# A change to a kernel

A Trainium2 kernel in raw Bass. Each change is traced through the code before it is run; then its result is given, and at the end why.

## The inputs

From the reference program:

~~~python
D_MODEL = 1024
BATCH = 1
SEQ = 256
DEPTH = 2
DEC_BATCH = 1
DEC_SEQ = 64
PAST_LEN = 256
CHUNK = 64
EPS = 1e-6
F32 = jnp.float32
D_RNN = 512
RNN_BLOCKS = 8
RNN_BLOCK = D_RNN // RNN_BLOCKS
CONV_W = 4
LRU_C = 8.0
D_POOL = 512
POOL_WINDOWS = (2, 4, 8, 16)
POOL_GROUPS = 4
POOL_GROUP = D_POOL // POOL_GROUPS
POOL_HIST = 15
N_HEADS = 8
HEAD_DIM = 64
ROT_DIM = HEAD_DIM // 4
ROPE_THETA = 500000.0
D_ATT = N_HEADS * 2 * HEAD_DIM
Q_BLOCK = 128
N_BRANCH = 3
IN_COLS = 2 * D_RNN + D_POOL + 3 * D_ATT + N_BRANCH * D_MODEL
PEER_HEADS = 8
D_KEY = 256
N_KEYS = 128
N_EXPERTS = N_KEYS * N_KEYS
PEER_TOPK = 16
PEER_BLOCK = 256
kernel_name = 'hybrid_rglru_pool_diffattn_peer_stream_step'
~~~

The reference program's inputs, by name, type and shape:

~~~text
x_prompt: float32 [1, 256, 1024]
x_sample: float32 [1, 64, 1024]
cache_k: float32 [2, 1, 256, 8, 2, 64]
cache_v: float32 [2, 1, 256, 8, 128]
state_conv: float32 [2, 1, 3, 512]
state_lru: float32 [2, 1, 512]
state_pool: float32 [2, 1, 15, 512]
norm1_g: float32 [2, 1024]
w_in: float32 [2, 1024, 7680]
conv_w: float32 [2, 4, 512]
conv_b: float32 [2, 512]
lru_wa: float32 [2, 8, 64, 64]
lru_ba: float32 [2, 512]
lru_wx: float32 [2, 8, 64, 64]
lru_bx: float32 [2, 512]
lru_L: float32 [2, 512]
pool_w: float32 [2, 4, 128, 128]
pool_scale: float32 [2, 512]
lam_q1: float32 [2, 64]
lam_k1: float32 [2, 64]
lam_q2: float32 [2, 64]
lam_k2: float32 [2, 64]
subln_g: float32 [2, 128]
proj_a: float32 [2, 512, 1024]
proj_b: float32 [2, 512, 1024]
proj_c: float32 [2, 1024, 1024]
w_out: float32 [2, 1024, 1024]
norm2_g: float32 [2, 1024]
peer_wq: float32 [2, 1024, 2048]
peer_subkeys: float32 [2, 2, 128, 128]
peer_u: float32 [2, 16384, 1024]
peer_v: float32 [2, 16384, 1024]
final_g: float32 [1024]
~~~

## The kernel

This version passes the check below. Parts that the changes do not touch are left out, as marked.

~~~python
from contextlib import ExitStack
import numpy as np
import concourse.bass as bass
from concourse import mybir
F32 = mybir.dt.float32
U32 = mybir.dt.uint32
ALU = mybir.AluOpType
ACT = mybir.ActivationFunctionType
AX_X = mybir.AxisListType.X
P = 128
DEPTH, D_MODEL, SEQ, DEC_SEQ, PAST = 2, 1024, 256, 64, 256
TOK = SEQ + DEC_SEQ
TILES = 3
TOKD = TILES * P
KC = D_MODEL // P
D_RNN = D_POOL = 512
RC = D_RNN // P
CONV_W, POOL_HIST, CHUNK = 4, 15, 64
HEADS, HD = 8, 64
HW = 2 * HD
ROT = HD // 8
N_BRANCH = 3
COL_Q = 2 * D_RNN + D_POOL
COL_G = COL_Q + 3 * HEADS * HW
PH, NK, TOPK = 8, 128, 16
N_EXPERTS = NK * NK
EPS = 1e-6
LRU_C = 8.0
FAR = -1e30
LOW = -3e38
SCALE = HD ** -0.5
CONV_HIST = CONV_W - 1
XA_S = CONV_HIST + SEQ
XA_W = XA_S + CONV_HIST + DEC_SEQ
XC_W = XA_W - CONV_HIST
XQ_S = POOL_HIST + SEQ
XQ_W = XQ_S + POOL_HIST + DEC_SEQ
ROW = dict(conv_state=0, pool_state=3, lru_state=18, conv_w=19, conv_b=23, lru_ba=24, lru_bx=25,
           lru_L=26, pool_scale=27)
NROW = 28
ST_CP, ST_PP, ST_CS, ST_PS, ST_LP, ST_LS = 0, 3, 18, 21, 36, 37
UNIT = 256
SLOTS = 5
HB = D_RNN // UNIT
GB = D_MODEL // UNIT
GROUP = 4
ROW_UV = 2 * D_MODEL
PICKS_T = (TOPK, TOPK, TOPK // 2)
ORDER = [(0, h) for h in range(PH)] + [(1, 0), (1, 1)]\
    + [x for h in range(PH - 2) for x in ((2, h), (1, h + 2))] + [(2, PH - 2), (2, PH - 1)]
UNITS = len(ORDER)
STEPS = [(n, g) for n, (t, _) in enumerate(ORDER) for g in range(PICKS_T[t] // GROUP)]
GROUPS = len(STEPS)
PICKS = GROUPS * GROUP
DONE_T = [GROUP * (1 + max(s for s, (n, _) in enumerate(STEPS) if ORDER[n][0] == t)) for t in range(TILES)]
BEGIN_T = [min(s for s, (n, _) in enumerate(STEPS) if ORDER[n][0] == t) for t in range(TILES)]
JOIN = [0] * 10 + [84, 160]
SLOT_OF, PREV, NTH = [], [], []
# ... lines 59 to 65 left out
RING_USES = [SLOT_OF.count(r) for r in range(len(JOIN))]
N_DG = 8
ACC = (0, 0, 4)
FF_UNITS = ((0, 0), (0, 1), (2, 0), (2, 1), (1, 0), (1, 1))
FF_SLOT = (0, 2, 3, 4, 1, 0)
FF_NTH = (0, 0, 0, 0, 0, 1)
FF_USES = [2, 1, 1, 1, 1]
BEFORE_REST = [FF_USES[i] + GB for i in range(SLOTS)]
BEFORE_Q = [BEFORE_REST[i] + 2 for i in range(2)]
SLOT_USES = [BEFORE_Q[i] + PH // 2 for i in range(2)] + BEFORE_REST[2:]
CHUNKS = 2 * KC
KEPT = 2
BLOCK_OF = [KC - KEPT + i if i < KEPT else i - KEPT for i in range(KC)]
REST = TOK - P
CHUNK_W = ((0, 1, 3), (2, 4))
AHEAD = 3
OUT_STEP = CHUNKS - 2
TURN_STEP = OUT_STEP + GB + 2
Q_STEP = TURN_STEP + 2
Q_BLOCKS = 2 * PH
TURNS = 2
TURN_BANK = ((2, 2, 2), (2, 4, 6))
class Signal:
    def __init__(self, sem, per_layer, unit=1, start=0):
        self.sem, self.per_layer, self.unit, self.start = sem, per_layer, unit, start
    def at(self, l, n):
        return self.sem, (l * self.per_layer + n) * self.unit + self.start
def build(nc, x_prompt, x_sample, cache_v, state_conv, state_lru, state_pool,
# ... lines 94 to 101 left out
    with ctx:
        def sb(name, shape, dt=F32):
            return ctx.enter_context(nc.sbuf_tensor(name, shape, dt))
        started = []
        def signal(name, per_layer, unit=1, start=0):
            s = Signal(ctx.enter_context(nc.semaphore(name)), per_layer, unit, start)
            if start:
                started.append(s)
            return s
        def landing(name, per_layer):
            return signal(name, per_layer, 16)
# ... lines 113 to 115 left out
            def cut(*shape, at=None):
                n = int(np.prod(shape))
                a = used[0] if at is None else at
                assert a + n <= size, (name, a, n)
                used[0] = a + n
                v = t[:, a:a + n]
                names = "abc"[:len(shape)]
                if len(shape) > 1:
                    v = v.rearrange(f"p ({' '.join(names)}) -> p {' '.join(names)}",
                                    **{names[i]: shape[i] for i in range(len(shape))})
                return v
            return cut
        X = sb("X", [P, TILES, D_MODEL])
        HT = sb("HT", [P, KC, TOKD])
        GC = sb("GC", [P, ROW_UV])
        G = GC[:, 0:D_MODEL]
        def two(a):
            return a.rearrange("p (k n) -> p k n", k=2)
        cut = parts("YT_SALL", 16 * TOK)
        YT = cut(16, TOK)
        SALL12 = cut(2, 2 * PH, NK, at=0)
        SHIFT = cut(D_MODEL)
        W = sb("W", [P, SLOTS, KC, UNIT])
        W2 = [W[:, i].rearrange("p c n -> p (c n)").rearrange("p (k c n) -> p k c n", k=2, c=KC) for i in range(SLOTS)]
        WH = [W2[i][:, k] for i in (0, 1, 3) for k in range(2)]
        cut = parts("WQKV_E", 2 * KC * 3 * HW)
        WQKV = cut(2, KC * 3 * HW)
        WQKV = [WQKV[:, i, :].rearrange("p (c n) -> p c n", c=KC) for i in range(2)]
        SALL0 = cut(2 * PH, NK, at=0)
        HN0 = cut(D_MODEL)
        STG = cut(2, NK)
        STG2 = cut(2, NK)
        CAND = cut(TOPK, TOPK)
        CAND2 = cut(TOPK, TOPK)
        UVX = cut(ROW_UV)
        cut = parts("MIX_RINGS", 8 * ROW_UV)
        MIX = cut(8, ROW_UV)
        HN = [HN0, MIX[:, 0, 0:D_MODEL], MIX[:, 0, D_MODEL:ROW_UV]]
        WF = [W[:, i].rearrange("p c n -> p (c n)") for i in range(SLOTS)]
        UV = [MIX[:, i, :] for i in range(1, 5)] + [UVX] + [MIX[:, i, :] for i in (5, 6, 7)] + [WF[i] for i in (2, 4, 3, 1)]
        OUTW = [two(x).rearrange("p k (c n) -> p k c n", c=KC) for x in (MIX[:, 1, :], MIX[:, 2, :], UVX, MIX[:, 0, :])]
        WQ012 = [MIX[:, i, :].rearrange("p (k c n) -> p k c n", k=2, c=KC) for i in (5, 6, 7)]
        XA = cut(RC, XA_W, at=0)
        XC = cut(RC, XC_W)
        RG = cut(RC, XC_W)
        IG = cut(RC, XC_W)
        DEC = cut(RC, XC_W)
        XQ = cut(RC, XQ_W)
        S1 = cut(RC, XQ_W)
        S2 = cut(RC, XQ_W)
        OALL = cut(TILES, HEADS, HW)
        ZH = cut(2, 2, 3 * HW)
        ZH = [ZH[:, i] for i in range(2)]
        ZS = cut(2, 3 * HW)
        SUMS = [(S1, S2)[c % 2][:, c, :] for c in range(RC)]
        POOL_PARTS = ((POOL_HIST, SEQ, 0), (XQ_S + POOL_HIST, DEC_SEQ, SEQ))
        MT = cut(KC, 2 * P, at=0)
        SGA = cut(2, N_BRANCH, UNIT, at=3 * ROW_UV)
        M0 = cut(D_MODEL, at=4 * ROW_UV)
        MT0 = cut(KC, P)
        QT = cut(TOKD, at=0)
        KT = cut(TOKD)
        PR = [cut(2, P), cut(2, 2 * P), cut(2, PAST + DEC_SEQ)]
        PC = [cut(P), cut(2 * P), cut(3 * P)]
        PTA = cut(3 * P)
        PTB = cut(3 * CHUNK)
        SQ = cut(TILES, HW)
        rows = cut(D_RNN, at=10672)
        SKR = cut(2, NK)
        LAMV = cut(4, HD)
        POOLW = cut(RC, P)
        PT = sb("PT", [P, RC, NROW])
        nsp = sb("nsp", [P, RC])
        spt = sb("spt", [P, 3, RC])
        SKT = sb("SKT", [P, 2, NK])
        BDA = sb("BDA", [P, RC, P])
        BDX = sb("BDX", [P, RC, P])
        SO = sb("SO", [P, RC, P])
        SOT = sb("SOT", [P, D_RNN])
        LD = sb("LD", [P, 2])
        LE = sb("LE", [P, 2])
        neg_lam = sb("neg_lam", [P, 1])
        LCON = sb("LCON", [P, 3])
        SUBG = sb("SUBG", [P, 1])
        QS = sb("QS", [P, 2, TOKD])
# ... lines 201 to 204 left out
        ROTT = sb("ROTT", [P, TILES, 2, 2 * ROT])
        PINV = sb("PINV", [P, 4, TOK])
# ... lines 207 to 212 left out
        CKV = GC[:, D_MODEL:ROW_UV].rearrange("p (i a t e) -> p i a t e", i=2, a=2, t=2)
        CK = [CKV[:, i, 0].rearrange("p t e -> p (t e)") for i in range(2)]
        CV = [CKV[:, i, 1] for i in range(2)]
        DG = GC[:, D_MODEL:D_MODEL + N_DG * CHUNK].rearrange("p (n c) -> p n c", n=N_DG)
        SG = sb("SG", [P, N_BRANCH, REST])
        HOT = sb("HOT", [P, 2, TOPK * TOPK])
# ... lines 219 to 223 left out
        MX = sb("MX", [P, 2, TOPK])
        IX = sb("IX", [P, 2, TOPK], U32)
        IXF = sb("IXF", [P, 2, TOPK])
        BS = sb("BS", [P, TOPK])
        BC = sb("BC", [P, TOPK], U32)
        CI = sb("CI", [P, 2, TOPK], U32)
        CIF = sb("CIF", [P, 2, TOPK])
        I12 = sb("I12", [P, 2, TOPK])
        IDF = sb("IDF", [P, TOPK])
        IDX = sb("IDX", [P, 2, TOPK], U32)
        BSM = sb("BSM", [P, TOPK])
        GEX = sb("GEX", [P, 2, TOPK])
        GSM = sb("GSM", [P, 2])
        GRC = sb("GRC", [P, 1])
        GATE = sb("GATE", [P, TOPK])
        AV = sb("AV", [P, GROUP])
        GV = sb("GV", [P, GROUP])
        WV = sb("WV", [P, GROUP])
        ps = ctx.enter_context(nc.psum_tensor("ps", [P, 8 * 512], F32))
        def bank(i, a=0, b=512):
            return ps[:, i * 512 + a:i * 512 + b]
        setup = signal("setup", 0)
        loaded_x = landing("loaded_x", 0)
# ... lines 247 to 318 left out
        mb_ev = signal("mb_ev", CHUNKS)
        mt_ready = signal("mt_ready", 1)
        xb_ev = signal("xb_ev", GB)
        x_done = signal("x_done", 2)
        ss_ready = signal("ss_ready", 1)
        wq012_in = [landing(f"wq012_in{i}", 1) for i in range(AHEAD)]
        wqh_in = landing("wqh_in", 2 * (PH - AHEAD))
        wqh_used = signal("wqh_used", PH - AHEAD)
        pq_ps = signal("pq_ps", PH)
        pq_ev = signal("pq_ev", Q_BLOCKS)
        sc_ps = signal("sc_ps", Q_BLOCKS)
        sc_ev = signal("sc_ev", Q_BLOCKS)
        best_ready = signal("best_ready", UNITS)
        gex_ready = signal("gex_ready", UNITS)
        idx_ready = signal("idx_ready", UNITS)
        uv_in = [landing(f"uv_in{i}", RING_USES[i]) for i in range(len(JOIN))]
        uv_free = signal("uv_free", PICKS)
        av_ready = signal("av_ready", GROUPS)
        gv_ready = signal("gv_ready", GROUPS)
        wv_ready = signal("wv_ready", GROUPS)
        dg_ready = signal("dg_ready", PICKS)
        shifted = signal("shifted", 2)
        acc_clear = signal("acc_clear", TILES)
        y_ready = signal("y_ready", 0)
        stored = landing("stored", 0)
        def turn(h, t):
            return 5 * (h // 2) + (t if t == 2 else t + 3 * (h % 2))
        def products(h, t):
            n = turn(h, t)
            return n + 1 + (n + 3) // 5
        def scores(t, m):
            a = ps[:, ((3, 7), (4, 6), (5, 2))[t][m] * 512:][:, 0:(P, 2 * P, PAST + DEC_SEQ)[t]]
            return a if t < 2 else a[0:DEC_SEQ]
        def chunk_done(l, c):
            return half_used[(3, 4)[c % 2]].at(l, c // 2 + 1)
        def bcast(row):
            return row.partition_broadcast(P)
        def small_loads(l):
            def row(name, n=1):
                return rows[ROW[name]:ROW[name] + n, :]
            def diag(t, half):
                a = half * HD
                return t[a:a + HD, :, a:a + HD]
            def blocks(w, half):
                return w[l].rearrange("(c two) i j -> two i c j", two=2)[half]
            return [
                (row("conv_state", CONV_HIST), state_conv[l, 0]),
# ... lines 366 to 386 left out
        NSMALL = 21
# ... lines 388 to 390 left out
        def _(sp):
            for t in range(2):
                sp.dma_start(X[:, t, :], x_prompt[0, t * P:(t + 1) * P, :]).then_inc(loaded_x.sem, 16)
            sp.dma_start(X[0:CHUNK, 2, :], x_sample[0]).then_inc(loaded_x.sem, 16)
            sp.dma_start(X[CHUNK:P, 2, :], x_sample[0]).then_inc(loaded_x.sem, 16)
            sp.dma_start(G, bcast(gains[0])).then_inc(gain_in.sem, 16)
            sp.wait_ge(setup.sem, 8)
            def unit(l, slot, n, srcs):
                sp.wait_ge(*w_used[slot].at(l, n))
                at = 0
                for k, src in enumerate(srcs):
                    c = src.shape[0] // P
                    i = sp.dma_start(W[:, slot, at:at + c, :], src.rearrange("(c p) n -> p c n", p=P))
                    at += c
                    i.then_inc(w_in_slot[slot].sem, 16)
            for l in range(DEPTH):
                def ff_unit(u):
                    kind, j = FF_UNITS[u]
                    unit(l, FF_SLOT[u], FF_NTH[u],
                         [w_in[l, :, kind * D_RNN + j * UNIT:kind * D_RNN + (j + 1) * UNIT]])
# ... lines 411 to 435 left out
                def blocks(slot, n, src):
                    sp.wait_ge(*w_used[slot].at(l, n))
                    sp.dma_start(two(W[:, slot].rearrange("p c n -> p (c n)")), src.rearrange("k p m -> p k m"))\
                        .then_inc(w_in_slot[slot].sem, 16)
                def half(i, src):
                    return sp.dma_start(WH[i].rearrange("p c n -> p (c n)"), src)
                for u in range(GB):
# ... lines 443 to 452 left out
                def chunk_weights(c):
                    dc = c // 2
                    for i in CHUNK_W[c % 2]:
                        if dc == KEPT:
                            sp.wait_ge(*half_used[(0, 0, 1, 1, 3)[i]].at(l, 1 + (0, 1, 0, 1, 0)[i]))
                        else:
                            sp.wait_ge(*half_used[i].at(l, dc))
                        half(i, merge_w[l, i, BLOCK_OF[dc]]).then_inc(half_in[i].sem, 16)
                def query_half(n):
                    if n == 0:
                        sp.wait_ge(*half_used[3].at(l, KEPT))
                    else:
                        sp.wait_ge(*(wqh_used.at(l, n // 2 + 1) if n % 2 else pq_ps.at(l, AHEAD + n // 2)))
                    half(5, query_w[l, 2 * AHEAD + n]).then_inc(wqh_in.sem, 16)
                def rest_out(u):
                    if u < 2:
                        for i in range(2 * u, 2 * u + 2):
                            sp.wait_ge(*half_used[i].at(l, KC))
                    blocks(u % 2, BEFORE_REST[u % 2] + u // 2, out_w[l, 2 * u:2 * u + 2])
# ... lines 472 to 489 left out
        def _(pool):
# ... lines 491 to 503 left out
            pool.iota(iota16[:, :], [[1, TOPK]], base=0, channel_multiplier=0,
                      allow_small_or_imprecise_dtypes=True).then_inc(setup.sem, 1)
            for n, base in enumerate((0, CHUNK, -CHUNK)):
                pool.affine_select(out=twins[:, :], in_=twins[:, :], compare_op=ALU.not_equal, fill=1.0,
                                   base=base, pattern=[[-1, P]], channel_multiplier=1).then_inc(setup.sem, 1)
# ... lines 509 to 527 left out
            def rotary(l, h):
                g, par = divmod(h, 2)
                kcol, vcol = slice(HW, 2 * HW), slice(2 * HW, 3 * HW)
                pool.wait_ge(*z_ev.at(l, turn(h, 1) + 1))
                rotate(l, 3 * g + 2 * par, ZH[par], ROTT[:, 0:2])
# ... lines 533 to 549 left out
            def gathers(l, n):
                t, first = ORDER[n][0], GROUP * STEPS.index((n, 0))
                pool.wait_ge(*idx_ready.at(l, n + 1))
                for j in range(PICKS_T[t]):
# ... lines 554 to 565 left out
                    else:
                        pool.wait_ge(*uv_free.at(l, PREV[p] + 1))
                    pool.indirect_dma_start(UV[r], None, table, bass.IndirectOffsetOnAxis(IDX[:, n % 2, j:j + 1], 0))\
                        .then_inc(uv_in[r].sem, 16)
# ... lines 570 to 583 left out
        def _(pe):
            pe.wait_ge(setup.sem, 13)
            def norm_turn(l, n, tiles):
                for t in tiles:
                    pe.wait_ge(*hn_ready.at(l, n * TILES + t + 1))
                    for a in range(TURNS):
                        done = (n * TILES + t) * TURNS + a
                        if done >= 2:
                            pe.wait_ge(*nt_ev.at(l, done - 1))
                        for c in range(KC // TURNS):
                            i = pe.transpose(bank(TURN_BANK[n][t] + a, c * P, (c + 1) * P),
                                             HN[t][:, (a * KC // TURNS + c) * P:(a * KC // TURNS + c + 1) * P],
                                             ident[:, :])
                        i.then_inc(nt_ps.sem, 1)
            def qkv(l, h, t, cs=range(KC)):
# ... lines 599 to 605 left out
                for c in cs:
# ... lines 607 to 611 left out
                    else:
                        for k in range(2):
                            i = pe.matmul(bank(n % 2, 0, 3 * HW)[k * CHUNK:(k + 1) * CHUNK],
                                          HT[:, c, SEQ:SEQ + DEC_SEQ], WQKV[k][:, c, :],
                                          start=c == 0, stop=c == KC - 1, skip_group_check=True)
                            if c == KC - 1:
                                i.then_inc(z_ps.sem, 1)
            def gate(l, u, b):
                pe.wait_ge(*sga_ev.at(l, u * N_BRANCH + (b + 1 - N_BRANCH)))
                pe.wait_ge(*w_in_slot[b].at(l, FF_USES[b] + u + 1))
                for c in range(KC):
                    i = pe.matmul(two(bank(b, 0, UNIT)), HT[:, c, 0:P], W2[b][:, :, c, :],
                                  start=c == 0, stop=c == KC - 1)
                i.then_inc(w_used[b].sem, 1)
# ... lines 626 to 638 left out
            def merged_turn(l, u):
                pe.wait_ge(*m0_ev.at(l, u + 1))
                if u >= 2:
                    pe.wait_ge(*mta_ev.at(l, u - 1))
                for k in range(2):
                    i = pe.transpose(bank(6 + u % 2, k * P, (k + 1) * P), M0[:, (2 * u + k) * P:(2 * u + k + 1) * P],
                                     ident[:, :])
                i.then_inc(mta_ps.sem, 1)
            def first_output(l, n, cs):
                for c in cs:
                    i = pe.matmul(two(bank(n, 0, UNIT)), MT0[:, c, :], OUTW[n][:, :, c, :],
                                  start=c == 0, stop=c == KC - 1, skip_group_check=True)
                if cs[-1] == KC - 1:
                    i.then_inc(xa_ps.sem, 1)
            def chunk(l, c, parts=(0, 1)):
                dc = c // 2
                def weights(i):
                    if dc < KEPT:
                        return W2[i][:, dc]
                    pe.wait_ge(*half_in[i].at(l, dc - KEPT + 1))
                    return WH[i]
                def product(to, w, rows, moving):
                    for n, r in enumerate(rows):
                        m = pe.matmul(to, w[:, r, :], moving[:, r, P:TOK], start=n == 0, stop=n == len(rows) - 1)
                    return m
# ... lines 664 to 678 left out
            def rest_output(l, u):
                pe.wait_ge(*mt_ready.at(l, 1))
                if u == 3:
                    pe.wait_ge(*xb_ev.at(l, 1))
                pe.wait_ge(*w_in_slot[u % 2].at(l, BEFORE_REST[u % 2] + u // 2 + 1))
                for t in range(2):
                    for c in range(KC):
                        i = pe.matmul(two(bank(4 + u % 3, t * UNIT, (t + 1) * UNIT)), MT[:, c, t * P:(t + 1) * P],
                                      W2[u % 2][:, :, c, :], start=c == 0, stop=c == KC - 1)
                i.then_inc(w_used[u % 2].sem, 1)
# ... lines 689 to 703 left out
            def first_scores(l, h):
                pe.wait_ge(*pq_ev.at(l, h + 1))
                for k in range(2):
                    i = pe.matmul(bank(7, (2 + k) * P, (3 + k) * P), QS[:, k, 0:P], SKT[:, k, :], start=True, stop=True)
                i.then_inc(sc_ps.sem, 1)
            def rest_queries(l, h):
                slot = h % 2
                pe.wait_ge(*sc_ev.at(l, PH + h - 1))
                pe.wait_ge(*w_in_slot[slot].at(l, BEFORE_Q[slot] + h // 2 + 1))
                for k in range(2):
                    for c in range(KC):
                        i = pe.matmul(bank(4 + 2 * slot, k * UNIT, (k + 1) * UNIT), W2[slot][:, k, c, :], HT[:, c, P:TOKD],
                                      start=c == 0, stop=c == KC - 1)
                i.then_inc(w_used[slot].sem, 1)
            def rest_scores(l, h):
                pe.wait_ge(*pq_ev.at(l, PH + h + 1))
                for k in range(2):
                    for t in range(2):
                        i = pe.matmul(bank(5 + 2 * (h % 2), (2 * k + t) * P, (2 * k + t + 1) * P),
                                      QS[:, k, t * P:(t + 1) * P], SKT[:, k, :], start=True, stop=True)
                i.then_inc(sc_ps.sem, 1)
            def head(l, h):
                g, par = divmod(h, 2)
                z = ZH[par]
                zs = ZS[:, g % 2, :]
                half = slice(par * DEC_SEQ, (par + 1) * DEC_SEQ)
                pe.wait_ge(*rot_done.at(l, 2 * (3 * g + 2 * par + 1)))
                pe.wait_ge(*ex_done.at(l, h * 2 * TILES))
# ... lines 732 to 749 left out
                pe.wait_ge(*o_ev.at(l, h))
                d = [slice(m * HD, (m + 1) * HD) for m in range(2)]
                for t in range(2):
                    for m in range(2):
                        pe.matmul(scores(t, m), QT[d[m], t * P:(t + 1) * P], KT[d[m], 0:(t + 1) * P],
                                  start=True, stop=True, skip_group_check=True).then_inc(s_ps.sem, 1)
                pe.wait_ge(*cache_in[par].at(l, 2 * g + 2))
                for past in (1, 0):
                    for m in range(2):
                        i = pe.matmul(scores(2, m)[:, slice(0, PAST) if past else slice(PAST, PAST + DEC_SEQ)],
                                      QT[d[m], SEQ + par * DEC_SEQ:SEQ + (par + 1) * DEC_SEQ],
                                      CK[par][d[m], :] if past else
                                      KT[d[m], SEQ + par * DEC_SEQ:SEQ + (par + 1) * DEC_SEQ],
                                      start=True, stop=True, skip_group_check=True)
                        if not past:
                            i.then_inc(s_ps.sem, 1)
# ... lines 766 to 780 left out
                for c in range(3):
                    i = pe.transpose(bank(4, c * CHUNK, (c + 1) * CHUNK), PC[2][0:DEC_SEQ, c * P:(c + 1) * P],
                                     ident[0:DEC_SEQ, 0:DEC_SEQ])
                i.then_inc(ptb_ps.sem, 1)
                pe.wait_ge(*pta_ev.at(l, h + 1))
                v = [z[:, t, 2 * HW:3 * HW] for t in range(2)]
                pe.matmul(bank(7, 0, P), PTA[:, 0:P], v[0], start=True, stop=True)
                pe.matmul(bank(7, P, 2 * P), PTA[:, P:2 * P], v[0], start=True, stop=False)
                pe.matmul(bank(7, P, 2 * P), PTA[:, 2 * P:3 * P], v[1], start=False, stop=True)
                pe.wait_ge(*ptb_ev.at(l, h + 1))
                for n, c in enumerate((own, *past)):
                    w = PTB[:, c * CHUNK:(c + 1) * CHUNK]
                    to = bank(7, 2 * P, 3 * P)[0:DEC_SEQ]
                    if n == 0:
                        pe.matmul(to, w[half], zs[half, 2 * HW:3 * HW], start=True, stop=False, skip_group_check=True)
                    else:
                        i = pe.matmul(to, w, CV[par][:, n - 1, :], start=False, stop=n == 2, skip_group_check=True)
                i.then_inc(att_done.sem, 1)
            def experts(l, s):
                t = ORDER[STEPS[s][0]][0]
                acc = ACC[t]
                for p in range(s * GROUP, (s + 1) * GROUP, 2):
                    pe.wait_ge(*dg_ready.at(l, p + 2))
                    pair = [(UV[SLOT_OF[p + i]][:, D_MODEL:ROW_UV], DG[:, (p + i) % N_DG, :]) for i in range(2)]
                    for a, b in ((pair[0], pair[1]),) if t < 2 else ((pair[0], pair[0]), (pair[1], pair[1])):
                        for d in range(2):
                            for swap, (v, w) in enumerate((a, b)):
                                for half in range(2):
                                    r = slice(half * CHUNK, (half + 1) * CHUNK)
                                    o = ((half + swap) % 2) * CHUNK
                                    n = (acc + 2 * half + d) * 512
                                    pe.matmul(ps[o:o + CHUNK, n:n + 512], w[r, :], v[r, d * 512:(d + 1) * 512],
                                              start=False, stop=False, skip_group_check=True)
                    pe.drain().then_inc(uv_free.sem, 2)
            norm_turn(0, 0, range(TILES))
            for l in range(DEPTH):
                pe.wait_ge(*nt_ev.at(l, TILES * TURNS))
                def ff(u):
                    pe.wait_ge(*w_in_slot[FF_SLOT[u]].at(l, FF_NTH[u] + 1))
                    for k in range(2):
                        n = 2 * u + k
                        if n >= 2:
                            pe.wait_ge(*ff_ev.at(l, n - 1))
                        for c in range(KC):
                            i = pe.matmul(bank(4 + n % 2, 0, TOK), W[:, FF_SLOT[u], c, k * P:(k + 1) * P],
                                          HT[:, c, 0:TOK], start=c == 0, stop=c == KC - 1)
                        i.then_inc((ff_ps, w_used[FF_SLOT[u]])[k].sem, 1)
                ff(0)
                pe.wait_ge(*small_in.at(l, NSMALL))
                for c in range(RC):
                    i = pe.transpose(bank(0, c * P, (c + 1) * P), rows[:, c * P:(c + 1) * P], ident[:, :])
                i.then_inc(par_ps.sem, 1)
                for a in range(2):
                    i = pe.transpose(bank(1, a * P, (a + 1) * P), SKR[:, a, :], ident[:, :])
# ... lines 835 to 838 left out
                for c in range(RC):
                    for j, wt in enumerate((BDA, BDX)):
                        if c >= 1:
                            pe.wait_ge(*sig_ev.at(l, 2 * c - 1 + j))
                        pe.matmul(bank(6 + j, 0, XC_W), wt[:, c, :], XC[:, c, :],
                                  start=True, stop=True).then_inc(bd_ps.sem, 1)
                ff(5)
                pe.wait_ge(*par_sb.at(l, 2))
# ... lines 847 to 850 left out
                for c in range(RC):
                    if c >= 2:
                        pe.wait_ge(*pl_ev.at(l, c - 1))
                    for a, n, at in POOL_PARTS:
                        i = pe.matmul(bank(4 + c % 2, at, at + n), POOLW[:, c, :], SUMS[c][:, a:a + n],
                                      start=True, stop=True)
                    i.then_inc(pl_ps.sem, 1)
                pe.wait_ge(*so_ready.at(l, 1))
# ... lines 859 to 943 left out
        def _(act):
            act.wait_ge(setup.sem, 13)
            act.wait_ge(loaded_x.sem, 4 * 16)
            def squares(tiles):
                for t in tiles:
                    act.activation(HN[t], X[:, t, :], ACT.Square, accum_out=ss[:, t:t + 1])
                    act.drain()
                    act.activation(sd[:, t:t + 1], ss[:, t:t + 1], ACT.Sqrt, bias=eps_c[:, :], scale=1.0 / D_MODEL)\
                        .then_inc(sq_done.sem, 1)
            def turned(l, n, tiles):
                for t in tiles:
                    for a in range(TURNS):
                        act.wait_ge(*nt_ps.at(l, (n * TILES + t) * TURNS + a + 1))
                        act.activation(HT[:, a * KC // TURNS:(a + 1) * KC // TURNS, t * P:(t + 1) * P],
                                       bank(TURN_BANK[n][t] + a).rearrange("p (c k) -> p c k", k=P), ACT.Copy)\
                            .then_inc(nt_ev.sem, 1)
            def z_out(l, h, t):
                g, par = divmod(h, 2)
                if t == 0 and h >= 2:
                    act.wait_ge(*att_done.at(l, h - 1))
                    act.wait_ge(*kv_stored.at(l, h - 1))
                act.wait_ge(*z_ps.at(l, products(h, t)))
                act.activation(ZH[par][:, t, :] if t < 2 else ZS[:, g % 2, :], bank(turn(h, t) % 2, 0, 3 * HW), ACT.Copy)\
                    .then_inc(z_ev.sem, 1)
            def head(l, h):
                g, par = divmod(h, 2)
                act.wait_ge(*qt_ps.at(l, h + 1))
                n = SEQ if par else TOKD
                act.activation(QT[:, 0:n], bank(2, 0, n), ACT.Copy).then_inc(qt_ev.sem, 1)
                for t in range(TILES):
                    act.wait_ge(*nb_ready.at(l, h * TILES + t + 1))
# ... lines 975 to 983 left out
                act.wait_ge(*pta_ps.at(l, h + 1))
                act.activation(PTA, bank(3, 0, 3 * P), ACT.Copy).then_inc(pta_ev.sem, 1)
            def exponents(l, unit, half):
                act.wait_ge(*best_ready.at(l, unit + 1))
                act.activation(GEX[:, half, :], BSM[:, :], ACT.Exp, accum_out=GSM[:, half:half + 1])\
                    .then_inc(gex_ready.sem, 1)
            def weights(l, s):
                act.wait_ge(*av_ready.at(l, s + 1))
                act.activation(GV[:, :], AV[:, :], ACT.Gelu).then_inc(gv_ready.sem, 1)
                act.wait_ge(*wv_ready.at(l, s + 1))
                for j in range(GROUP):
                    p = s * GROUP + j
                    if p >= N_DG:
                        act.wait_ge(*uv_free.at(l, p + 1 - N_DG))
                    act.activation(DG[:, p % N_DG, :], twins[:, 0:CHUNK], ACT.Copy, scale=WV[:, j:j + 1])\
                        .then_inc(dg_ready.sem, 1)
            squares(range(TILES))
            turned(0, 0, range(TILES))
            for l in range(DEPTH):
                def ff(u):
                    kind, j = FF_UNITS[u]
                    for k in range(2):
# ... lines 1006 to 1010 left out
                        else:
                            buf, h0, s0 = ((XA, CONV_HIST, XA_S + CONV_HIST), None,
                                           (XQ, POOL_HIST, XQ_S + POOL_HIST))[kind]
                            act.activation(buf[:, c, h0:h0 + SEQ], src[:, 0:SEQ], ACT.Copy)
                            act.activation(buf[:, c, s0:s0 + DEC_SEQ], src[:, SEQ:TOK], ACT.Copy)
                        act.drain().then_inc(ff_ev.sem, 1)
                ff(0)
# ... lines 1018 to 1026 left out
                for c in range(RC):
                    for j, (dst, row) in enumerate(((RG, "lru_ba"), (IG, "lru_bx"))):
                        act.wait_ge(*bd_ps.at(l, 2 * c + j + 1))
                        act.activation(dst[:, c, :], bank(6 + j, 0, XC_W), ACT.Sigmoid,
# ... lines 1031 to 1044 left out
                for c in range(RC):
                    act.wait_ge(*pl_ps.at(l, c + 1))
                    act.activation(YT[:, RC + c, :], bank(4 + c % 2, 0, TOK), ACT.Copy,
                                   scale=PT[:, c, ROW["pool_scale"]:ROW["pool_scale"] + 1])\
                        .then_inc(pl_ev.sem, 1)
# ... lines 1050 to 1054 left out
                def gates(u):
                    if u >= 2:
                        act.wait_ge(*m0_ev.at(l, u - 1))
                    for b in range(N_BRANCH):
                        act.wait_ge(*w_used[b].at(l, FF_USES[b] + u + 1))
                        act.activation(SGA[:, u % 2, b, :], bank(b, 0, UNIT), ACT.Sigmoid).then_inc(sga_ev.sem, 1)
                gates(0)
                for hh in range(HEADS):
                    act.wait_ge(*yt_ps.at(l, hh + 1))
                    act.activation(YT[:, 2 * RC + hh, :], bank(6 + hh % 2, 0, TOK), ACT.Copy, scale=SUBG[:, 0:1])\
                        .then_inc(yt_ev.sem, 1)
                for u in range(GB):
                    if u + 1 < GB:
                        gates(u + 1)
                    act.wait_ge(*mta_ps.at(l, u + 1))
                    act.activation(MT0[:, 2 * u:2 * u + 2, :], two(bank(6 + u % 2, 0, UNIT)), ACT.Copy)\
                        .then_inc(mta_ev.sem, 1)
                def chunk(c):
                    act.wait_ge(*chunk_done(l, c))
                    if c >= 2:
                        act.wait_ge(*mb_ev.at(l, c - c % 2))
                    if c % 2 == 0:
                        act.activation(SG[:, 0:2, :], two(bank(4, 0, 2 * REST)), ACT.Sigmoid).then_inc(sb_ev.sem, 1)
                    else:
                        act.activation(SG[:, 2, :], bank(5, 0, REST), ACT.Sigmoid).then_inc(sb_ev.sem, 1)
                def first_queries(h):
                    act.wait_ge(*pq_ps.at(l, h + 1))
                    act.activation(QS[:, :, 0:P], two(bank(7, 0, 2 * P)), ACT.Copy).then_inc(pq_ev.sem, 1)
                def first_scores(h):
                    act.wait_ge(*sc_ps.at(l, h + 1))
                    act.activation(SALL0[:, 2 * h:2 * h + 2, :], two(bank(7, 2 * P, 4 * P)), ACT.Copy)\
                        .then_inc(sc_ev.sem, 1)
                def rest_queries(h):
                    act.wait_ge(*w_used[h % 2].at(l, BEFORE_Q[h % 2] + h // 2 + 1))
                    act.activation(QS[:, :, 0:UNIT], two(bank(4 + 2 * (h % 2))), ACT.Copy).then_inc(pq_ev.sem, 1)
                def rest_scores(h):
                    act.wait_ge(*sc_ps.at(l, PH + h + 1))
                    act.activation(SALL12[:, :, 2 * h:2 * h + 2, :].rearrange("p t a k -> p a t k"),
                                   bank(5 + 2 * (h % 2)).rearrange("p (a t k) -> p a t k", a=2, t=2),
                                   ACT.Copy).then_inc(sc_ev.sem, 1)
                def shift(t):
                    act.wait_ge(*uv_free.at(l, DONE_T[t]))
                    for half in range(2):
                        r, o = slice((1 - half) * CHUNK, (2 - half) * CHUNK), slice(half * CHUNK, (half + 1) * CHUNK)
                        n = (ACC[t] + 2 * half) * 512
                        i = act.activation(SHIFT[o, :], ps[r, n:n + D_MODEL], ACT.Copy)
                    i.then_inc(shifted.sem, 1)
                act.activation(LE[:, 0:1], eps_c[:, :], ACT.Sqrt)
                for n in range(GB):
                    act.wait_ge(*xa_ev.at(l, n + 1))
                    i = act.activation(HN[0][:, n * UNIT:(n + 1) * UNIT], X[:, 0, n * UNIT:(n + 1) * UNIT], ACT.Square,
                                       accum_out=ssq[:, n:n + 1])
                act.drain().then_inc(sqa_done.sem, 1)
                act.wait_ge(*ssa_ready.at(l, 1))
                act.activation(sd[:, 0:1], ss[:, 0:1], ACT.Sqrt, bias=eps_c[:, :], scale=1.0 / D_MODEL)\
                    .then_inc(sq_done.sem, 1)
                turned(l, 1, [0])
                first_queries(0)
                first_scores(0)
                first_queries(1)
                chunk(0)
                first_scores(1)
                exponents(l, 0, 0)
                chunk(1)
                first_queries(2)
                first_scores(2)
                exponents(l, 1, 1)
                for s in range(GROUPS):
                    weights(l, s)
# ... lines 1124 to 1137 left out
                    if 0 <= h < PH and at == 0:
                        rest_queries(h)
                    if 0 <= h < PH and at == 1:
                        rest_scores(h)
                    n, g = STEPS[s]
                    if s + 1 == GROUPS or STEPS[s + 1][0] != n:
                        if n + 2 < UNITS:
                            exponents(l, n + 2, n % 2)
                    if s + 1 == BEGIN_T[1]:
                        shift(0)
                    if s == BEGIN_T[1] + 1:
                        act.wait_ge(*x_done.at(l, 1))
                        squares([0])
                    if s * GROUP == DONE_T[1]:
                        shift(1)
                    if s * GROUP == DONE_T[1] + 2 * GROUP:
                        act.wait_ge(*x_done.at(l, 2))
                        squares([1])
                act.drain().then_inc(layer_done.sem, 1)
                turned(l + 1, 0, [0])
                act.activation(LE[:, 0:1], eps_c[:, :], ACT.Sqrt)
                turned(l + 1, 0, [1])
                act.wait_ge(*ss_ready.at(l, 1))
                act.activation(sd[:, 2:3], ss[:, 2:3], ACT.Sqrt, bias=eps_c[:, :], scale=1.0 / D_MODEL)\
                    .then_inc(sq_done.sem, 1)
                turned(l + 1, 0, [2])
                act.wait_ge(*layer_done.at(l, 4))
        @block.vector
        def _(dve):
            dve.wait_ge(setup.sem, 13)
            dve.wait_ge(loaded_x.sem, 4 * 16)
            def fence():
                dve.drain()
            def normed(l, n, t):
                dve.wait_ge(*sq_done.at(l, n * TILES + t + 1))
                dve.reciprocal(rstd[:, t:t + 1], sd[:, t:t + 1])
                fence()
                dve.wait_ge(*gain_in.at(l, n + 1))
                dve.scalar_tensor_tensor(out=HN[t], in0=X[:, t, :], scalar=rstd[:, t:t + 1],
                                         in1=G, op0=ALU.mult, op1=ALU.mult).then_inc(hn_ready.sem, 1)
            def head(l, h):
                par = h % 2
                dve.wait_ge(*kt_ps.at(l, h + 1))
                n = SEQ if par else TOKD
                dve.tensor_copy(KT[:, 0:n], bank(3, 0, n)).then_inc(kt_ev.sem, 1)
                for t in range(TILES):
                    dve.wait_ge(*s_ps.at(l, (h * TILES + t + 1) * 2))
                    r = P if t < 2 else DEC_SEQ
                    if t < 2:
                        n = P * (t + 1)
                        for m in range(2):
                            dve.memset(scores(t, m)[0:CHUNK, n - CHUNK:n], FAR)
                        fence()
                    for m in range(2):
# ... lines 1192 to 1213 left out
                dve.wait_ge(*ptb_ps.at(l, h + 1))
                dve.tensor_copy(PTB[:, :], bank(4, 0, 3 * CHUNK)).then_inc(ptb_ev.sem, 1)
                dve.wait_ge(*att_done.at(l, h + 1))
                dve.tensor_copy(OALL[:, 0:2, h, :], bank(7, 0, 2 * P).rearrange("p (t e) -> p t e", t=2))
# ... lines 1218 to 1223 left out
            def lists(t, h):
                return SALL0[:, 2 * h:2 * h + 2, :] if t == 0 else SALL12[:, t - 1, 2 * h:2 * h + 2, :]
            def best_keys(t, h):
                dve.tensor_copy(STG, lists(t, h))
                fence()
                for a in range(2):
                    dve.max(out=MX[:, a, 0:8], in_=STG[:, a, :])
                fence()
                for a in range(2):
                    dve.match_replace(out=STG2[:, a, :], in_to_replace=MX[:, a, 0:8], in_values=STG[:, a, :],
                                      imm_value=LOW)
                    dve.max_index(out=IX[:, a, 0:8], in_max=MX[:, a, 0:8], in_values=STG[:, a, :])
                fence()
            def candidates():
                for a in range(2):
                    dve.max(out=MX[:, a, 8:16], in_=STG2[:, a, :])
                fence()
                for a in range(2):
                    dve.max_index(out=IX[:, a, 8:16], in_max=MX[:, a, 8:16], in_values=STG2[:, a, :])
                dve.tensor_tensor(CAND, MX[:, 0, :].unsqueeze(2).to_broadcast([P, TOPK, TOPK]),
                                  MX[:, 1, :].unsqueeze(1).to_broadcast([P, TOPK, TOPK]), ALU.add)
                fence()
                dve.max(out=BS[:, 0:8], in_=CAND.rearrange("p a b -> p (a b)"))
                dve.tensor_copy(IXF[:, :, :], IX[:, :, :])
                fence()
            def best_pairs(l, unit):
# ... lines 1250 to 1260 left out
                fence()
            def indices(t, half):
                dve.tensor_scalar(CI[:, 0, :], BC[:, :], 4, None, ALU.logical_shift_right)
                dve.tensor_scalar(CI[:, 1, :], BC[:, :], TOPK - 1, None, ALU.bitwise_and)
# ... lines 1265 to 1282 left out
                if t < 2:
                    dve.tensor_scalar(IDX[:, half, :], IDF[:, :], LCON[:, 2:3], None, ALU.add)
                else:
                    for i in range(2):
                        r = slice(i * CHUNK, (i + 1) * CHUNK)
                        dve.tensor_scalar(IDX[r, half, 0:8], IDF[r, i * 8:(i + 1) * 8], LCON[r, 2:3], None, ALU.add)
                dve.drain().then_inc(idx_ready.sem, 1)
            def gates(l, unit, half):
                dve.wait_ge(*gex_ready.at(l, unit + 1))
                dve.reciprocal(GRC[:, :], GSM[:, half:half + 1])
                fence()
                dve.tensor_scalar(GATE[:, :], GEX[:, half, :], GRC[:, :], None, ALU.mult)
                fence()
            def dots(l, t, s):
                for j in range(GROUP):
                    p = s * GROUP + j
                    dve.wait_ge(*uv_in[SLOT_OF[p]].at(l, NTH[p] + 1))
                    u = UV[SLOT_OF[p]][:, 0:D_MODEL]
                    dve.tensor_tensor_reduce(u, u, HN[t], 1.0, 0.0, ALU.mult, ALU.add, AV[:, j:j + 1])
                dve.drain().then_inc(av_ready.sem, 1)
            def weigh(l, t, g, s):
                dve.wait_ge(*gv_ready.at(l, s + 1))
                a = g * GROUP
                if t < 2:
                    dve.tensor_tensor(WV[:, :], GV[:, :], GATE[:, a:a + GROUP], ALU.mult)
                else:
                    for i in range(2):
                        r = slice(i * CHUNK, (i + 1) * CHUNK)
                        dve.tensor_tensor(WV[r, :], GV[r, :], GATE[r, i * 8 + a:i * 8 + a + GROUP], ALU.mult)
                dve.drain().then_inc(wv_ready.sem, 1)
            def route(l, n, parts):
                t, h = ORDER[n]
                for part in parts:
                    if part == 0:
                        dve.wait_ge(*sc_ev.at(l, (PH if t else 0) + h + 1))
                        best_keys(t, h)
                    elif part == 1:
                        candidates()
                    elif part == 2:
                        best_pairs(l, n)
                    else:
                        indices(t, n % 2)
# ... lines 1325 to 1336 left out
                    if c + 1 == CHUNKS:
                        fence()
                        dve.tensor_copy(MT[:, :, REST:2 * P], MT[:, :, P:REST]).then_inc(mt_ready.sem, 1)
            def rest_output(l, u):
                dve.wait_ge(*w_used[u % 2].at(l, BEFORE_REST[u % 2] + u // 2 + 1))
                x = X[:, 1:3, u * UNIT:(u + 1) * UNIT]
                dve.tensor_tensor(x, x, two(bank(4 + u % 3)), ALU.add).then_inc(xb_ev.sem, 1)
            def clear(t):
                dve.memset(ps[:, ACC[t] * 512:(ACC[t] + 4) * 512], 0.0).then_inc(acc_clear.sem, 1)
            def add_experts(l, t):
                dve.wait_ge(*uv_free.at(l, DONE_T[t]))
                sums = [ps[:, n * 512:n * 512 + D_MODEL] for n in (ACC[t], ACC[t] + 2)]
                if t < 2:
                    for half in range(2):
                        r = slice(half * CHUNK, (half + 1) * CHUNK)
                        dve.tensor_tensor(X[r, t, :], X[r, t, :], sums[half][r, :], ALU.add)
                    fence()
                    dve.wait_ge(*shifted.at(l, t + 1))
                    dve.tensor_tensor(X[:, t, :], X[:, t, :], SHIFT, ALU.add)
                else:
                    dve.tensor_tensor(X[:, t, :], X[:, t, :], sums[0], ALU.add)
                    fence()
                    dve.tensor_tensor(X[:, t, :], X[:, t, :], sums[1], ALU.add)
            for t in range(TILES):
                normed(0, 0, t)
            dve.drain().then_inc(gain_used.sem, 1)
            for l in range(DEPTH):
                dve.wait_ge(*small_in.at(l, NSMALL))
                for a in range(2):
                    dve.tensor_tensor_reduce(LAMV[:, 2 * a, :], LAMV[:, 2 * a, :], LAMV[:, 2 * a + 1, :], 1.0, 0.0,
                                             ALU.mult, ALU.add, LD[:, a:a + 1])
                dve.tensor_tensor(SUBG[:, :], SUBG[:, :], LCON[:, 1:2], ALU.mult)
                dve.drain().then_inc(lam_dot.sem, 1)
                dve.wait_ge(*par_ps.at(l, 1))
                dve.tensor_copy(PT[:, :, :], bank(0).rearrange("p (c r) -> p c r", c=RC)[:, :, 0:NROW])\
                    .then_inc(par_sb.sem, 1)
                dve.wait_ge(*par_ps.at(l, 2))
                dve.tensor_copy(SKT[:, :, :], bank(1, 0, 2 * NK).rearrange("p (a k) -> p a k", a=2))\
                    .then_inc(par_sb.sem, 1)
                fence()
                L = PT[:, :, ROW["lru_L"]]
                dve.tensor_scalar(nsp[:, :], L, -1.0, 0.0, ALU.mult, ALU.max)
                dve.tensor_scalar(spt[:, 1, :], L, -1.0, None, ALU.mult)
                fence()
                dve.tensor_tensor(spt[:, 0, :], L, spt[:, 1, :], ALU.min)
# ... lines 1382 to 1497 left out
                for s in range(GROUPS):
# ... lines 1499 to 1517 left out
                    if s == BEGIN_T[2] - 1:
                        dve.wait_ge(*sc_ev.at(l, Q_BLOCKS))
                        clear(2)
                    if s * GROUP == DONE_T[1] + GROUP:
                        add_experts(l, 1)
                        dve.drain().then_inc(x_done.sem, 1)
# ... lines 1524 to 1538 left out
_INS = ['x_prompt', 'x_sample', 'cache_v', 'state_conv', 'state_lru', 'state_pool',
# ... lines 1540 to 1542 left out
_OUTS = [(1, 256, 1024), (1, 64, 1024),
         (2, 1, 256, 8, 2, 64), (2, 1, 256, 8, 128), (2, 1, 3, 512), (2, 1, 512), (2, 1, 15, 512),
         (2, 1, 64, 8, 2, 64), (2, 1, 64, 8, 128), (2, 1, 3, 512), (2, 1, 512), (2, 1, 15, 512)]
def constants():
    pos = np.concatenate([np.arange(SEQ), PAST + np.arange(DEC_SEQ), PAST + np.arange(DEC_SEQ)])
    inv = np.float32(500000.0) ** (-np.arange(ROT, dtype=np.float32) / np.float32(ROT))
    ang = pos.astype(np.float32)[:, None] * inv.astype(np.float32)[None, :]
    rot = np.stack([np.cos(ang), np.sin(ang)], axis=1).astype(np.float32).reshape(TILES, P, 2, 1, ROT)
    rot = np.concatenate([rot, rot], axis=3).reshape(TILES, P, 2, 2 * ROT)
    t = np.concatenate([np.arange(SEQ), PAST + np.arange(DEC_SEQ)])
    counts = np.stack([np.minimum(t + 1, w) for w in (2, 4, 8, 16)])
    pool_inv = (1.0 / counts).astype(np.float32)
    lam = [0.8 - 0.6 * np.exp(-0.3 * l) for l in range(DEPTH)]
    lc = np.array([[x, 1.0 - x, l * N_EXPERTS] for l, x in enumerate(lam)], np.float32)
    return {"rot_table": rot, "pool_inv": pool_inv, "layer_consts": lc}
def kernel(**inputs):
# ... lines 1559 to 1565 left out
    def blocks(w):
        l, d, m = w.shape
        return w.reshape(l, d // P, P, m // P, P).transpose(0, 3, 2, 1, 4).reshape(l, m // P, P, d)
# ... lines 1569 to 1578 left out
    for name, a in [(n, inputs[n]) for n in _INS] + list(constants().items()) + list(rows.items()):
        a = _np.ascontiguousarray(a)
        arrays[f"in_{name}_dram"] = a
        args.append(nc.dram_tensor(f"in_{name}_dram", a.shape, _mybir.dt.from_np(a.dtype), kind="ExternalInput").ap())
    for i, shape in enumerate(_OUTS):
        args.append(nc.dram_tensor(f"out_{i}_dram", shape, _mybir.dt.float32, kind="ExternalOutput").ap())
# ... lines 1585 to 1588 left out
~~~

## The check

Each version is built for the chip and then run in the instruction-level simulator with its race detector on. The run must end, and the outputs must be finite and agree with the reference within bounds. A version can fail by a data race, a semaphore race, a deadlock, NaN or inf, wrong values, a read of memory that it has not written, or a refusal by the build. The simulator fills memory that was never written with NaN and refuses most reads of bytes that still belong to an earlier tile.

## Change 1, to the kernel above

~~~diff
--- before.py
+++ after.py
@@ -135,6 +135,7 @@
         YT = cut(16, TOK)
         SALL12 = cut(2, 2 * PH, NK, at=0)
         SHIFT = cut(D_MODEL)
+        SHIFT2 = cut(D_MODEL, at=0)
         W = sb("W", [P, SLOTS, KC, UNIT])
         W2 = [W[:, i].rearrange("p c n -> p (c n)").rearrange("p (k c n) -> p k c n", k=2, c=KC) for i in range(SLOTS)]
         WH = [W2[i][:, k] for i in (0, 1, 3) for k in range(2)]
@@ -337,7 +338,8 @@
         gv_ready = signal("gv_ready", GROUPS)
         wv_ready = signal("wv_ready", GROUPS)
         dg_ready = signal("dg_ready", PICKS)
-        shifted = signal("shifted", 2)
+        first_sums = signal("first_sums", 1)
+        shifted = signal("shifted", TILES + 1)
         acc_clear = signal("acc_clear", TILES)
         y_ready = signal("y_ready", 0)
         stored = landing("stored", 0)
@@ -802,15 +804,14 @@
                 for p in range(s * GROUP, (s + 1) * GROUP, 2):
                     pe.wait_ge(*dg_ready.at(l, p + 2))
                     pair = [(UV[SLOT_OF[p + i]][:, D_MODEL:ROW_UV], DG[:, (p + i) % N_DG, :]) for i in range(2)]
-                    for a, b in ((pair[0], pair[1]),) if t < 2 else ((pair[0], pair[0]), (pair[1], pair[1])):
-                        for d in range(2):
-                            for swap, (v, w) in enumerate((a, b)):
-                                for half in range(2):
-                                    r = slice(half * CHUNK, (half + 1) * CHUNK)
-                                    o = ((half + swap) % 2) * CHUNK
-                                    n = (acc + 2 * half + d) * 512
-                                    pe.matmul(ps[o:o + CHUNK, n:n + 512], w[r, :], v[r, d * 512:(d + 1) * 512],
-                                              start=False, stop=False, skip_group_check=True)
+                    for d in range(2):
+                        for swap, (v, w) in enumerate(pair):
+                            for half in range(2):
+                                r = slice(half * CHUNK, (half + 1) * CHUNK)
+                                o = ((half + swap) % 2) * CHUNK
+                                n = (acc + 2 * half + d) * 512
+                                pe.matmul(ps[o:o + CHUNK, n:n + 512], w[r, :], v[r, d * 512:(d + 1) * 512],
+                                          start=False, stop=False, skip_group_check=True)
                     pe.drain().then_inc(uv_free.sem, 2)
             norm_turn(0, 0, range(TILES))
             for l in range(DEPTH):
@@ -1099,6 +1100,16 @@
                         n = (ACC[t] + 2 * half) * 512
                         i = act.activation(SHIFT[o, :], ps[r, n:n + D_MODEL], ACT.Copy)
                     i.then_inc(shifted.sem, 1)
+                def swap():
+                    act.wait_ge(*uv_free.at(l, DONE_T[2]))
+                    for n, other in ((1, SHIFT2), (0, SHIFT)):
+                        if n == 0:
+                            act.wait_ge(*first_sums.at(l, 1))
+                        for half in range(2):
+                            r, o = slice((1 - half) * CHUNK, (2 - half) * CHUNK), slice(half * CHUNK, (half + 1) * CHUNK)
+                            a = (ACC[2] + 2 * n) * 512
+                            i = act.activation(other[o, :], ps[r, a:a + D_MODEL], ACT.Copy)
+                        i.then_inc(shifted.sem, 1)
                 act.activation(LE[:, 0:1], eps_c[:, :], ACT.Sqrt)
                 for n in range(GB):
                     act.wait_ge(*xa_ev.at(l, n + 1))
@@ -1156,6 +1167,7 @@
                 act.drain().then_inc(layer_done.sem, 1)
                 turned(l + 1, 0, [0])
                 act.activation(LE[:, 0:1], eps_c[:, :], ACT.Sqrt)
+                swap()
                 turned(l + 1, 0, [1])
                 act.wait_ge(*ss_ready.at(l, 1))
                 act.activation(sd[:, 2:3], ss[:, 2:3], ACT.Sqrt, bias=eps_c[:, :], scale=1.0 / D_MODEL)\
@@ -1355,8 +1367,14 @@
                     dve.tensor_tensor(X[:, t, :], X[:, t, :], SHIFT, ALU.add)
                 else:
                     dve.tensor_tensor(X[:, t, :], X[:, t, :], sums[0], ALU.add)
-                    fence()
-                    dve.tensor_tensor(X[:, t, :], X[:, t, :], sums[1], ALU.add)
+                    dve.drain().then_inc(first_sums.sem, 1)
+                    for n, other in enumerate((SHIFT2, SHIFT)):
+                        dve.wait_ge(*shifted.at(l, t + n + 1))
+                        if n == 0:
+                            dve.tensor_tensor(X[:, t, :], X[:, t, :], sums[1], ALU.add)
+                            fence()
+                        dve.tensor_tensor(X[:, t, :], X[:, t, :], other, ALU.add)
+                        fence()
             for t in range(TILES):
                 normed(0, 0, t)
             dve.drain().then_inc(gain_used.sem, 1)
~~~

### Trace

1. The diff, hunk by hunk.
   - Buffers: `SHIFT2 = cut(D_MODEL, at=0)` names columns 0..1023 of YT_SALL.
   - Semaphores: adds `first_sums` (1 per layer); `shifted` goes from 2 to `TILES + 1` = 4 per layer.
   - PE `experts`: tile 2 takes the pairing of tiles 0 and 1 (banks 4 to 7), with half the matmuls.
   - ACT: new `swap()` reads banks 6,7 into SHIFT2 and banks 4,5 into SHIFT.
   - ACT order: `swap()` sits after `turned(l + 1, 0, [0])` and the Sqrt into LE, before `turned(l + 1, 0, [1])`.
   - DVE `add_experts`, tile 2: adds sums[0], sums[1], SHIFT2 and SHIFT, with one increment and two waits.

2. Space and names. The YT_SALL size is 16*320 = 5120. SALL12 takes 2*16*128 = 4096, so SHIFT is 4096..5119. SHIFT2 resets `used[0]` to 1024, but the next line is `W = sb(...)`, and no later cut of this part is printed. The assert sees 1024 <= 5120. SBUF does not grow.

3. Arithmetic on PE. Does the new pairing lose terms? Tile 2 holds the 64 sample tokens twice (`X[0:CHUNK, 2, :]` and `X[CHUNK:P, 2, :]`), each half with 8 of the 16 picks. A token therefore needs all picks from both source halves.
   - Before: each pick was written to both output halves, so every partition of sums[0] held source half 0, and of sums[1] source half 1.
   - Now, half=0: pair[0] goes to o=0 and pair[1] to o=64, both in banks 4 (d=0) and 5 (d=1).
   - Now, half=1: pair[0] goes to o=64 and pair[1] to o=0, in banks 6 and 7.
   - A token's total is low plus high of sums[0], plus low plus high of sums[1].
   - DVE adds sums[0], sums[1] and both swapped copies, so each of the four parts is counted once on each partition half. The total is right.

4. PE legality. Each bank receives from one row half only: 4,5 from rows 0..63 and 6,7 from rows 64..127. Two row tiles therefore never write one bank, which the Trainium skill's PSUM page names as a collision. `start=False` over `clear(2)`, which memsets all four banks to 0.0, adds onto zero or overwrites it; the same page calls zero the safe seed whatever the written bits. The picks per group stay 4, so the pairs stay even, and `pe.drain().then_inc(uv_free.sem, 2)` still counts 320 per layer.

5. The swap loop. n=1: a = (4+2)*512, banks 6,7. For half=0, r=64..127 and o=0..63; for half=1 the reverse. n=0: a = 4*512, banks 4,5, into SHIFT. Operands are fp32 with partition starts of 0 or 64; ACT may read PSUM and write SBUF. All 128 partitions of each copy are written before the increment on the second activation. That increment covers the first activation too, since ScalarE's queue is strict FIFO and the update fires on completion. This is the form `shift` already uses.

6. `shifted` counts. Per layer: shift(0) makes 1, shift(1) makes 2, SHIFT2 makes 3, SHIFT makes 4. DVE waits `shifted.at(l, t + n + 1)` with t=2: 3, then 4. For l=1: shift(0) gives 5, and DVE waits at(1,1) = 4+1 = 5; the last waits are 7 and 8. All increments come from ACT in order. `first_sums.at(l, 1)` is l+1, with one increment per layer by DVE. No other increment can satisfy these waits early.

7. PSUM collisions. Can ACT and DVE touch one bank at once?
   - Both wait for `uv_free.at(l, DONE_T[2])`. `ORDER` ends with (2,7), so DONE_T[2] = 320 and no expert matmul is left.
   - DVE reads banks 4,5 while ACT reads 6,7.
   - ACT reads 4,5 only after `first_sums`, which sits on `dve.drain()` after the sums[0] add.
   - DVE reads 6,7 only after `shifted` 3, which is after ACT's reads of 6,7.
   - The early transposes of the next norm use `TURN_BANK[0]` = 2, so banks 2 and 3. The next `ff` on bank 4 waits `nt_ev.at(l, TILES * TURNS)` in the next layer; the last of those increments come from ACT after `swap()`. Closed.

8. SHIFT2 over SALL12. Columns 0..1023 are tile 1's lists for heads 0 to 3. ACT wrote them, and DVE reads them in `best_keys` through `lists`. The last reader precedes its unit's `idx_ready`, hence the gathers, dots, DG and `uv_free` of 320. `swap()` waits for that final count, so the write follows every read. ACT's own older writes lie behind many later instructions and `act.drain().then_inc(layer_done.sem, 1)`.

9. SHIFT reuse. shift(1)'s data is read by `add_experts(l, 1)`, followed by `dve.drain().then_inc(x_done.sem, 1)`. The new write to SHIFT waits for `first_sums`, which DVE increments later. No overlap.

10. Does the early `layer_done` increment matter? ACT signals before `swap()`, so a waiter on it is not held for the swap. The swap touches only banks 4..7 and YT_SALL. The printed next-layer writers of YT are `YT[:, RC + c, :]` (column 1280 up) and heads at row 8 and up, all behind the next `ff`. Rows 0 to 3, which lie under SHIFT2, have a writer in omitted lines; the new layer's `ff` products, however, need tile 2's norm, after DVE's adds. DVE's `fence()` closes its reads of SHIFT2 and SHIFT.

11. X adds on DVE. Order: sums[0], drain with increment; wait 3; sums[1], fence; SHIFT2, fence; wait 4; SHIFT, fence. Every read-after-write of X has a drain between. Each PSUM add takes one PSUM input.

12. Deadlock. ACT reaches `swap()` only after `turned(l + 1, 0, [0])`, which needs PE's transposes of tile 0 and so DVE's `normed(l + 1, 0, 0)`. DVE's new wait for `shifted` 3 needs `swap()`. A cycle exists if DVE calls `add_experts(l, 2)` before that norm. Those DVE lines (within 1524 to 1538 or 1499 to 1517) are omitted and are not guessed at.
   - The printed side allows the safe order: `squares([0])` runs at BEGIN_T[1]+1, far before step 79, and its result needs nothing of tile 2.
   - `turned(..., [0])` stands before `swap()` and before ACT's wait for `ss_ready`, so tile 0 does not depend on tile 2's sums.
   - PE on tile 1 waits `nt_ev` 1 and 2, both supplied by `turned` for tile 0 ahead of `swap()`. If PE then stalls for tile 2, the swap needs nothing further from it.
   - Between the two new waits: `first_sums` precedes DVE's wait for 3, and ACT's step to 3 does not need it. No cycle there.

13. Last layer. With l=1 `swap()` still runs, since the surrounding calls carry no condition. `first_sums` reaches 2 and `shifted` 8, matching the waits.

14. Weighing. Values, banks, counts and reuse all close. The riskiest new access is ACT's read of banks 4,5 beside DVE's, closed by `act.wait_ge(*first_sums.at(l, 1))`. The one remaining exposure is step 12's omitted DVE order, which would hang if adverse; nothing printed points that way. The forecast is a pass.

Verdict before the run: it passes the check (chance of passing: 86 in 100).

### Result

The version passed the check. It also gave the right result on a Trainium2 chip.

## Why change 1 passed

A near version failed with a data race:

~~~text
PsumBankConflict: PSUM bank conflict (core 0): Activation READ(ps) and the earlier DVE READ(ps) both use PSUM bank 4, partitions 64-95, and nothing orders them: the earlier instruction is DVE instruction #1938 and engine Activation is only synchronized with DVE instructions through #1935.
Prior Instruction I-16262 : DVE TensorTensor wait:S[uv_free]>=320 out=[dt.float32@X_set+2048:[[3072, 128], [1, 1024]]] in=[dt.float32@X_set+2048:[[3072, 128], [1, 1024]], dt.float32@ps_set+2048:[[4096, 128], [1, 1024]]] op=AluOpType.add 
[cut]
~~~

From that version to this one:

~~~diff
--- before.py
+++ after.py
@@ -339,4 +339,5 @@
         wv_ready = signal("wv_ready", GROUPS)
         dg_ready = signal("dg_ready", PICKS)
+        first_sums = signal("first_sums", 1)
         shifted = signal("shifted", TILES + 1)
         acc_clear = signal("acc_clear", TILES)
@@ -1102,5 +1103,7 @@
                 def swap():
                     act.wait_ge(*uv_free.at(l, DONE_T[2]))
-                    for n, other in enumerate((SHIFT, SHIFT2)):
+                    for n, other in ((1, SHIFT2), (0, SHIFT)):
+                        if n == 0:
+                            act.wait_ge(*first_sums.at(l, 1))
                         for half in range(2):
                             r, o = slice((1 - half) * CHUNK, (2 - half) * CHUNK), slice(half * CHUNK, (half + 1) * CHUNK)
@@ -1365,10 +1368,12 @@
                 else:
                     dve.tensor_tensor(X[:, t, :], X[:, t, :], sums[0], ALU.add)
-                    fence()
-                    dve.tensor_tensor(X[:, t, :], X[:, t, :], sums[1], ALU.add)
-                    for n, other in enumerate((SHIFT, SHIFT2)):
+                    dve.drain().then_inc(first_sums.sem, 1)
+                    for n, other in enumerate((SHIFT2, SHIFT)):
+                        dve.wait_ge(*shifted.at(l, t + n + 1))
+                        if n == 0:
+                            dve.tensor_tensor(X[:, t, :], X[:, t, :], sums[1], ALU.add)
+                            fence()
+                        dve.tensor_tensor(X[:, t, :], X[:, t, :], other, ALU.add)
                         fence()
-                        dve.wait_ge(*shifted.at(l, t + n + 1))
-                        dve.tensor_tensor(X[:, t, :], X[:, t, :], other, ALU.add)
             for t in range(TILES):
                 normed(0, 0, t)
~~~

After the last expert matmul two engines read the same four PSUM banks: ACT in `swap()` and DVE in `add_experts(l, 2)`, both released by `uv_free` at 320. The PSUM page of the Trainium skill counts two reads of one bank and quadrant as a collision, so sharing that wait is not enough.

The near version had only that wait. Its `enumerate((SHIFT, SHIFT2))` started ACT on bank 4 while DVE's first add read `sums[0]`, banks 4 and 5. The message names this pair: an Activation read of bank 4, partitions 64-95, against the DVE TensorTensor waiting `uv_free`>=320.

Here the engines take opposite ends. ACT copies banks 6 and 7 first, while DVE adds banks 4 and 5. ACT turns to banks 4 and 5 only after `act.wait_ge(*first_sums.at(l, 1))`, whose increment sits on `dve.drain()` behind that add. DVE reads `sums[1]` only after `dve.wait_ge(*shifted.at(l, t + n + 1))`, value 3 in layer 0, raised when ACT's reads of 6 and 7 are complete. The two handoffs close both bank pairs, and neither waits on the other's second half. The old kernel needed none of this: ACT never read tile 2's sums, and `shift` served only tiles 0 and 1.

The trace in hindsight. The forecast was right. Step 7 decided it, naming both handoffs that the near version lacks. Recounts agree: tile 2 has 8 units of 2 groups, so 16 groups; tiles 0 and 1 have 8 units of 4 each, 64 groups; 80 groups make 320 picks, and `DONE_T[2]` is 320. `shifted` reaches 3 and 4, then 7 and 8.

Step 12 is right in "far before step 79, and its result needs nothing of tile 2": `squares([0])` runs at `BEGIN_T[1] + 1`, which is 33, so the timing holds, and tile 0's sums are complete by then; 

Steps 10 and 12 rested on left-out DVE and YT lines; the pass settles the order of `add_experts(l, 2)` for the simulator, and the chip run gave the right result.

To carry over. When a change makes a second engine read PSUM banks that another engine reads after the same semaphore, check that each bank and quadrant that both read passes from one engine to the other through a wait, since the Trainium skill counts two reads of one bank and quadrant as a collision.
